# A change to a kernel

A Trainium2 kernel in raw Bass. Each change is traced through the code before it is run; then its result is given, and at the end why.

## The inputs

From the reference program:

~~~python
D_MODEL = 1024
BATCH = 1
SEQ = 256
DEPTH = 2
HEAD_DIM = 64
BLOCK_Q = 128
ROPE_THETA = 10000.0
LN_EPS = 1e-5
N_SB_HEADS = D_MODEL // (2 * HEAD_DIM)
N_DSA_HEADS = D_MODEL // (2 * HEAD_DIM)
N_IDX_HEADS = 4
IDX_DIM = 64
DSA_TOPK_MAX = 256
N_DIFF_HEADS = D_MODEL // (2 * HEAD_DIM)
DIFF_DIM = HEAD_DIM
D_FF = ((-(-8 * D_MODEL // 3)) + 255) // 256 * 256
SB_W = N_SB_HEADS * HEAD_DIM
DSA_W = N_DSA_HEADS * HEAD_DIM
EVEN_SPLITS = (SB_W, SB_W, SB_W, DSA_W, HEAD_DIM, HEAD_DIM, N_IDX_HEADS * IDX_DIM, IDX_DIM, N_IDX_HEADS)
EVEN_IN = sum(EVEN_SPLITS)
EVEN_OUT = SB_W + DSA_W
DIFF_W = N_DIFF_HEADS * 2 * DIFF_DIM
N_EVEN = (DEPTH + 1) // 2
N_ODD = DEPTH // 2
ALPHA = (2 * DEPTH) ** 0.25
BETA = (8 * DEPTH) ** -0.25
F32 = jnp.float32
DEPTH_2 = 1
N_META = 16
HGRN_HEADS = 8
HGRN_EXPAND = 128
HGRN_FDIM = HGRN_HEADS * HGRN_EXPAND
HGRN_VDIM = D_MODEL
HGRN_HEAD_V = HGRN_VDIM // HGRN_HEADS
CONV_DIM = D_MODEL
CONV_WIDTH = 3
D_FF_2 = 2816
FFN_CONV_WIDTH = 3
def setup_inputs(seed=0):
    out = dict(first_inputs(seed))
    for name, value in second_inputs(seed + 1).items():
        if name != "x":
            out[name + "_2"] = value
    return out
def setup_inputs(seed=0):
    import zlib
    import numpy as np
    out = dict(_drawn_inputs(seed))
    spreads = {}
    factors = {'lam_q1': 187.456,
     'lam_k1': 36.576,
     'lam_q2': 8.0,
     'lam_k2': 8.0,
     'subln_g': 8.0,
     'lb_param_2': 8.0,
     'attn_norm_w_2': 2.86,
     'hgrn_norm_w_2': 31.603,
     'ffn_norm_w_2': 13.736,
     'ffn_conv_b_2': 20.764,
     'final_norm_w_2': 21.499}
    for name, (base, spread) in spreads.items():
        noise = np.random.default_rng([zlib.crc32(name.encode()), seed]).standard_normal(out[name].shape)
        drawn = base * np.exp(spread * noise) if base else spread * noise
        out[name] = jnp.asarray(drawn.astype(out[name].dtype))
    for name, factor in factors.items():
        out[name] = (out[name] * factor).astype(out[name].dtype)
    return out
~~~

## The kernel

This version passes the check below. Parts that the changes do not touch are left out, as marked.

~~~python
import math
from contextlib import ExitStack
import numpy as np
import concourse.bass as bass
from concourse import mybir
F32 = mybir.dt.float32
F32R = mybir.dt.float32r
I32 = mybir.dt.int32
ALU = mybir.AluOpType
ACT = mybir.ActivationFunctionType
P = 128
D = 1024
KT = D // P
T1 = 256
META = 16
T2 = META + T1
FF = 2816
FT = FF // P
UNIT = 1024
RAW = 8
SPLIT = 4
LEAD = 3
DEPTH = 2
# ... lines 24 to 31 left out
LEVELS = (64, 32, 16, 8, 4, 2, 1)
ROUND = 1.5 * 2.0 ** 23
SEGMENTS = [
# ... lines 35 to 61 left out
START, SPLIT_UNITS = starts()
MOD_UNITS = SEGMENTS[0][1]
LATE_UNITS = 8
SECTIONS = 6 * DEPTH
SIDE = SECTIONS - 3
# ... lines 67 to 129 left out
def build(nc, weights, side_weights, xT, metaT, vecs, consts, positions, out):
    with ExitStack() as ctx:
        def sb(name, shape, dt=F32, on=ctx):
            return on.enter_context(nc.sbuf_tensor(name, shape, dt))
        def sem(name):
            return ctx.enter_context(nc.semaphore(name))
        raw = sb("raw", [P, RAW, UNIT])
        whi = sb("whi", [P, SPLIT, UNIT], F32R)
        wlo = sb("wlo", [P, SPLIT, UNIT], F32R)
        x = sb("x", [P, KT, T2])
        xa = sb("xa", [P, KT, T1])
        cst = sb("cst", [P, NCST])
        vec = sb("vec", [P, NVEC])
        mods = sb("mods", [P, 2 * 6 * KT])
        small = sb("small", [P, 96])
        affine = sb("affine", [P, 3, 4, KT])
# ... lines 146 to 154 stand in the diff
        meta_pairs = sb("meta_pairs", [META, HEADS, META])
        with ExitStack() as ffn:
            hhi = sb("hhi", [P, KT, T2], F32R, ffn)
            hlo = sb("hlo", [P, KT, T2], F32R, ffn)
            ahi = sb("ahi", [P, FT, T2], F32R, ffn)
            alo = sb("alo", [P, FT, T2], F32R, ffn)
        free_hhi = sb("free_hhi", [P, KT * T2])
        free_hlo = sb("free_hlo", [P, KT * T2])
# ... lines 163 to 180 stand in the diff
        def rec_tok(n):
            return side_conv[0:META, 0:D] if n == 0 else free_hhi[:, D * (n - 1):D * n]
        def state(n):
            return free_hlo[:, D * n:D * n + D]
# ... lines 185 to 188 left out
        load_done = [sem(f"load_done{n}") for n in range(RAW // 2)]
        acc_free = [sem(f"acc_free{n}") for n in range(4)]
        names = """hi_ready lo_ready units_done small_loaded cst_loaded x_loaded pos_loaded act_step dve_step pool_step
            csilu_ready first_used side_loaded0 side_loaded1 side_done side_used mods_done mods_ready affine_ready xa_ready x_norm h_f32 hhi_ready h_ready angles_ready trig_ready
            mean_ready d_ready sq_ready var_ready std_ready vt_mm vt_read rope_mm rope_done
# ... lines 194 to 200 left out
        S = {n: sem(n) for n in names}
        (hi_ready, lo_ready, units_done, small_loaded, cst_loaded, x_loaded, pos_loaded, act_step, dve_step, pool_step,
         csilu_ready, first_used, side_loaded0, side_loaded1, side_done, side_used, mods_done, mods_ready, affine_ready, xa_ready, x_norm, h_f32, hhi_ready, h_ready, angles_ready, trig_ready,
         mean_ready, d_ready, sq_ready, var_ready, std_ready, vt_mm, vt_read, rope_mm, rope_done,
# ... lines 205 to 218 left out
        def lin(i, m, per=8):
            return m if i is None else i * per + m
# ... lines 221 to 226 left out
            def wait(self, back=0):
                self.eng.wait_ge(self.s, lin(self.i, self.n - back, self.per))
        def each(eng, n, fn, head=0, tail=0, steps=None, per=0):
# ... lines 230 to 233 left out
            if rounds:
                first = steps.n if steps else 0
# ... lines 236 to 247 left out
        def unit_loaded(eng, i, m):
            c = (m + MOD_UNITS + (LATE_UNITS if m >= SEG["even"] else 0)) // RAW + 1
            eng.wait_ge(load_done[((m + MOD_UNITS) % RAW) // 2], lin(i, 16 * c, 16))
# ... lines 251 to 265 left out
        SEG = {name: n for name, n, _ in SEGMENTS}
# ... lines 267 to 270 left out
        def _(sp):
            sp.dma_start(vec[:, :], vecs).then_inc(small_loaded, 16)
            sp.dma_start(pos[:, :], positions.partition_broadcast(P)).then_inc(pos_loaded, 16)
            slots = RAW // 2
            def load(s, chunk):
                sp.dma_start(raw[:, 2 * s:2 * s + 2, :].rearrange("p a b -> p (a b)"), weights[chunk])\
                    .then_inc(load_done[s], 16)
# ... lines 278 to 283 left out
            for name, n, kind in SEGMENTS:
                first, split0, _ = START[name]
                chunks = min(n // 2, CHUNKS - slots - first // 2)
                def follow(i, j):
                    if kind == "mod":
                        sp.wait_ge(first_used, lin(i, (MOD_UNITS if name == "late" else 0) + 2 * j + 2))
                    else:
                        sp.wait_ge(lo_ready, lin(i, split0 + 2 * j + 2))
                    load((first // 2 + j) % slots, lin(i, first // 2 + j + slots, slots))
# ... lines 293 to 306 left out
        def _(act):
            st = Steps(act, act_step)
            A = nc.scalar.activation
            def split(i, m):
# ... lines 311 to 313 left out
                A(whi[:, m % SPLIT, :], raw[:, (m + MOD_UNITS) % RAW, :], ACT.Copy).then_inc(hi_ready, 1)
            def prime(seg):
                for m in range(LEAD):
                    split(None, START[seg][1] + m)
# ... lines 318 to 324 stand in the diff
            def copy_hi(H, t):
                for n in range(KT):
                    act.wait_ge(h_f32, 8 * H + n + 1)
                    A(hhi[:, n, 0:t], tile[:, n % 4, 0:t], ACT.Copy).then_inc(hhi_ready, 1)
            def norm(L, t, eps, deviations=True):
                view = x[:, :, T2 - t:T2]
                nc.scalar.preload_act_table_set("natural_log_exp_and_others")
                for half in range(2):
# ... lines 333 to 336 left out
                    elif L == 5:
                        for n in range(4 * half, 4 * half + 4):
                            acc_read(act, None, START["out2"][2] + n)
# ... lines 340 to 343 left out
                    sq = big[:, 0, 4 * half * t:4 * half * t + 4 * t].rearrange("p (k t) -> p k t", k=4)
# ... lines 345 to 362 left out
            act.wait_ge(small_loaded, 32)
            A(small[:, 0:KT], V("c", 0, KT), ACT.Silu).then_inc(csilu_ready, 1)
            act.wait_ge(angles_ready, 1)
            A(trig[:, 0, :], tile[:, 2, 0:T1], ACT.Sin).then_inc(trig_ready, 1)
# ... lines 367 to 374 stand in the diff
                    unit_done(act, i, m0 + j)
                    A(qkv[:, mine(i, j), 0:T1], acc[(a0 + j) % 4][:, 0:T1], ACT.Copy)\
                        .then_inc(acc_free[(a0 + j) % 4], 1)
                segment(seg, unit)
            to_qkv("even")
# ... lines 380 to 390 left out
            for h in range(HEADS):
# ... lines 392 to 394 left out
                e = lev[:, 0, 384 * (h % 2):384 * (h % 2) + 384]
# ... lines 396 to 399 left out
                A(e, e, ACT.Ln, bias=1.0).then_inc(soft_done, 1)
                if h >= 1:
                    stick_weights(h - 1)
                if h >= 3 and h % 2 == 1:
# ... lines 404 to 409 stand in the diff
                    act.wait_ge(idx_mm, 2 * qt + n + 1)
                    A(big[:, qt, 2 * n * w:2 * n * w + 2 * w], acc[2 * qt + n][:, 0:2 * w], ACT.Relu,
                      scale=0.125).then_inc(relu_done, 1)
            def softmax(t0, turns, comps, after):
                for t in range(turns + 3 * comps):
                    if t < turns:
                        w = P * ((t // comps) % 2 + 1)
                        act.wait_ge(s_masked, t0 + t + 1)
                        s = lev[:, 1, 256 * (t % 8):256 * (t % 8) + w]
                        A(s, s, ACT.Exp, bias=small[:, 16 + t % 8:17 + t % 8], scale=-1.0,
                          accum_out=small[:, 24 + t % 8:25 + t % 8]).then_inc(p_exp, 1)
                    g, r = divmod(t - 3 * comps + 1, comps)
                    if g >= 0 and r == 0 and g < 16:
# ... lines 423 to 428 left out
                        A(lev[:, 2, half], turned[g % 2][:, 0:w], ACT.Copy).then_inc(pt_ready, 1)
# ... lines 430 to 438 left out
            def ffn_tiles(seg, f, t):
                _, m0, a0 = START[seg]
# ... lines 441 to 444 left out
                def unit(i, j):
                    k = j // 2
                    if j % 2 == 0:
                        unit_done(act, i, m0 + j)
                        if k >= 2:
                            acc_read(act, i, a0 + j - 3)
                        A(side[:, k % 2, 0:t], acc[(a0 + j) % 4][:, 0:t], ACT.Silu)\
# ... lines 452 to 466 left out
            A(small[:, 52:54], aux[3][:, 0:2], ACT.Exp).then_inc(lam_exp, 1)
# ... lines 468 to 471 left out
            def diff_square(h):
                act.wait_ge(o_copied, h + 1)
                A(big[:, 1, 256 * h:256 * h + 256], big[:, 0, 256 * h:256 * h + 256], ACT.Square).then_inc(o_sq, 1)
# ... lines 475 to 479 left out
            for n in range(6):
# ... lines 481 to 487 left out
                if n >= 2:
                    k = n - 2
                    act.wait_ge(on_f32, k + 1)
                    A(hhi[:, 2 * k:2 * k + 2, 0:T1],
                      big[:, 0, 512 * k:512 * k + 512].rearrange("p (k t) -> p k t", k=2), ACT.Copy).then_inc(o_hi, 1)
# ... lines 493 to 501 left out
            def conv_unit(i, j):
# ... lines 503 to 506 left out
                if r == 0:
                    if k >= 2:
                        acc_read(act, i, a0c + j - 7)
                    A(side[:, k % 2, :], bank[:, 0:T2], ACT.Copy).then_inc(acc_free[(a0c + j) % 4], 1)
# ... lines 511 to 516 left out
            def gate_unit(i, j):
                k, r = divmod(j, 2)
                unit_done(act, i, m0g + j)
                if r == 0:
                    if k >= 2:
                        act.wait_ge(conv_out, 8 + k - 1)
                    A(side[:, k % 2, :], acc[(a0g + j) % 4][:, 0:T2], ACT.Sigmoid).then_inc(sig_ready, 1)
# ... lines 524 to 533 left out
            def qfv_unit(i, j):
                unit_done(act, i, m0q + j)
                b = (a0q + j) % 4
                if j < 8:
# ... lines 538 to 541 left out
                    A(side[:, j % 2, :], acc[b][:, 0:T2], ACT.Sigmoid).then_inc(sig_ready, 1)
# ... lines 543 to 546 left out
                else:
                    A(big[:, 2, (j - 16) * T2:(j - 15) * T2], acc[b][:, 0:T2], ACT.Copy).then_inc(acc_free[b], 1)
# ... lines 549 to 568 left out
            A(small[:, 80:88], G[:, :, META + P - 1], ACT.Exp).then_inc(last_exp, 1)
            for n in range(4):
                act.wait_ge(kd_mm, n + 1)
                rows = META if n < 2 else P
                A(lev[0:rows, 1, 512 * n:512 * n + 512], aux[n][0:rows, :], ACT.Copy).then_inc(kd_read, 1)
# ... lines 574 to 576 left out
            for h in range(HEADS):
                act.wait_ge(out_mm, h + 1)
                A(lev[:, 0, T2 * h:T2 * h + T2], acc[h % 4][:, 0:T2], ACT.Square).then_inc(head_sq, 1)
            for h in range(HEADS + 2):
# ... lines 581 to 585 left out
                if 1 <= h <= HEADS:
                    st.wait(1 if h < HEADS else 0)
                    A(side[:, (h - 1) % 2, :], side[:, (h - 1) % 2, :], ACT.Exp, scale=-0.5).then_inc(head_std, 1)
# ... lines 589 to 591 left out
            segment("out2", lambda i, j: None)
            norm(5, T2, RMS_EPS, False)
            copy_hi(5, T2)
            _, m0f, a0f = START["ffn2"]
            def silu(i, k):
# ... lines 597 to 599 left out
                A(side[:, k % 2, :], conv[:, k % 2, :], ACT.Silu).then_inc(gate_act, 1)
# ... lines 601 to 615 left out
            segment("ffn2", ffn2_unit, head=4)
            high(None, FT - 2)
            high(None, FT - 1)
            segment("down2", lambda i, j: None)
            norm(6, T1, RMS_EPS, False)
        @block.vector
        def _(dve):
            st = Steps(dve, dve_step)
            v = nc.vector
            def split(i, m):
                dve.wait_ge(hi_ready, lin(i, m + 1))
                v.tensor_tensor(wlo[:, m % SPLIT, :], raw[:, (m + MOD_UNITS) % RAW, :], whi[:, m % SPLIT, :].bitcast(F32),
                                ALU.subtract).then_inc(lo_ready, 1)
            def prime(seg):
                for m in range(LEAD):
                    split(None, START[seg][1] + m)
# ... lines 632 to 638 stand in the diff
                    fn(i, j)
                each(dve, SEG[seg], unit, max(head, 4 if m0 == 0 else 0), LEAD if seg in ("even", "down2") else 0, steps, per)
            def low(dst, src, high):
                return v.tensor_tensor(dst, src, high.bitcast(F32), ALU.subtract)
            def add_mods(group, sections, parts):
                dve.wait_ge(mods_done, sections)
                for n, (a, b, one) in enumerate(parts):
                    bias = V("b_mod", a, b - a)
                    ins = v.scalar_tensor_tensor(mods[:, a:b], aux[3][:, a:b], float(one), bias, ALU.add, ALU.add)
                    if n == len(parts) - 1:
                        ins.then_inc(mods_ready, 1)
                dve.wait_ge(mods_ready, group)
# ... lines 651 to 660 left out
            MODULATION = {0: (0, 0), 1: (0, 3), 2: (1, 0), 3: (1, 3)}
            def modulate(H, n):
                layer, s = MODULATION[H]
                v.tensor_scalar(tile[:, n % 4, 0:T1], x[:, n, META:T2], M(layer, s + 1, n), M(layer, s, n),
                                ALU.mult, ALU.add).then_inc(h_f32, 1)
# ... lines 666 to 671 left out
            def prepare_affine(L):
                layer, s_ = MODULATION[L + 1]
                scale, shift = M(layer, s_ + 1, 0, 8), M(layer, s_, 0, 8)
# ... lines 675 to 677 left out
                v.tensor_tensor(affine[:, L, 1, :], affine[:, L, 1, :], shift, ALU.add).then_inc(affine_ready, 1)
# ... lines 679 to 707 left out
            st(v.tensor_scalar(turns, ang, 1.0 / (2 * math.pi), ROUND, ALU.mult, ALU.add))
            st.wait()
            st(v.tensor_scalar(turns, turns, -ROUND, None, ALU.add))
            for part in TWO_PI:
                st.wait()
                st(v.scalar_tensor_tensor(ang, turns, -part, ang, ALU.mult, ALU.add))
# ... lines 714 to 719 left out
            v.tensor_scalar(tile[:, 2, 0:T1], tile[:, 2, 0:T1], -1.0, math.pi / 2, ALU.mult, ALU.add)\
                .then_inc(angles_ready, 1)
            st(v.tensor_tensor(small[:, 72:80], V("lb", 0, KT), V("lb", KT, KT), ALU.max))
            st.wait()
            v.tensor_tensor(small[:, 56:64], V("lb", 0, KT), small[:, 72:80], ALU.subtract)
            v.tensor_tensor(small[:, 64:72], V("lb", KT, KT), small[:, 72:80], ALU.subtract).then_inc(lb_diff, 1)
            dve.wait_ge(lb_exp, 1)
            st(v.tensor_tensor(small[:, 72:80], small[:, 56:64], small[:, 64:72], ALU.add))
            st.wait()
            st(v.reciprocal(small[:, 72:80], small[:, 72:80]))
            st.wait()
            st(v.tensor_tensor(small[:, 56:64], small[:, 56:64], small[:, 72:80], ALU.mult))
            st.wait()
            st(v.tensor_scalar(small[:, 64:72], small[:, 56:64], -1.0, 1.0, ALU.mult, ALU.add))
            st(v.tensor_scalar(small[:, 48:49], V("subln_g"), 1.0 - LAMBDA_INIT, None, ALU.mult))
# ... lines 735 to 738 left out
            st(v.memset(mod_sums[0], 0.0))
            st(v.memset(mod_sums[1], 0.0))
            dve.wait_ge(csilu_ready, 1)
            st.wait()
            for u in range(MOD_UNITS):
                if u % 2 == 0:
                    dve.wait_ge(load_done[(u % RAW) // 2], 16 * (u // RAW + 1))
                if u >= 1:
                    dve.wait_ge(first_used, u)
# ... lines 748 to 773 stand in the diff
                    t_ = qkv[:, tr, 0:T1]
                    src = acc[r_ % 4][:, 256:512] if doubled else t_
                    a, b = big[:, 2, 512 * (r_ % 2):512 * (r_ % 2) + 256], big[:, 2, 512 * (r_ % 2) + 256:512 * (r_ % 2) + 512]
                    st(v.tensor_tensor(a, src, trig[:, 0, :], ALU.mult))
                    st(v.tensor_tensor(b, acc[r_ % 4][:, 0:256], trig[:, 1, :], ALU.mult))
                    st.wait()
                    v.tensor_tensor(t_, a, b, ALU.add).then_inc(rope_done, 1)
            rope(EVEN_ROPE, 0)
            def stick_exponents(h):
                dve.wait_ge(tri_done, h + 1)
                if h >= 2:
                    dve.wait_ge(sb_mm, h - 1)
                v.scalar_tensor_tensor(stick_w[h % 2], acc[h % 3][:, 0:384], 0.0,
                                       C("past_neg", 384), ALU.min, ALU.add).then_inc(xmin_done, 1)
            def out_low(g, n):
                dve.wait_ge(o_hi, g + 1)
                low(hlo[:, g, 0:T1], aux[n % 2][:, 0:T1], hhi[:, g, 0:T1]).then_inc(o_done, 1)
            for h in range(HEADS):
                dve.wait_ge(abs_done, h + 1)
                if h >= 2:
                    dve.wait_ge(tri_done, h - 1)
                s_ = side_conv[:, 384 * (h % 2):384 * (h % 2) + 384]
# ... lines 796 to 801 stand in the diff
                st.wait()
                v.tensor_tensor(s_, s_, C("past", 384), ALU.mult).then_inc(sp_ready, 1)
                if h >= 3 and h % 2 == 1:
# ... lines 805 to 810 stand in the diff
                st(v.tensor_scalar(small[:, 32 + 4 * qt:36 + 4 * qt], wi, 0.5, None, ALU.mult))
            st.wait()
            for n in range(4):
                for qt in range(2):
                    w = P * (qt + 1)
                    dve.wait_ge(relu_done, 2 * qt + n % 2 + 1)
                    sc = lev[:, 0, 256 * qt:256 * qt + w]
                    at_ = (2 * (n % 2) + n // 2) * w
                    rl = big[:, qt, at_:at_ + w]
                    wi = small[:, 32 + 4 * qt + n:33 + 4 * qt + n]
                    if n == 0:
                        st(v.tensor_scalar(sc, rl, wi, None, ALU.mult))
                    else:
                        st.wait(1)
                        st(v.scalar_tensor_tensor(sc, rl, wi, sc, ALU.mult, ALU.add))
            scores = [lev[:, 0, 256 * qt:256 * qt + P * (qt + 1)] for qt in range(2)]
            masks = [C("causal", P * (qt + 1), at=P * (1 - qt)) for qt in range(2)]
            for qt in range(2):
                st.wait(1)
                st(v.tensor_tensor(scores[qt], scores[qt], masks[qt], ALU.add))
            for n in range(TOPK // 8):
                for qt in range(2):
                    st.wait(1)
                    st(v.max(small[:, 40:48] if qt == 0 else small[:, 80:88], scores[qt]))
                for qt in range(2):
                    st.wait(1)
                    best = small[:, 40:48] if qt == 0 else small[:, 80:88]
# ... lines 838 to 841 left out
            for qt in range(2):
                st.wait(1)
                st(v.tensor_tensor(scores[qt], scores[qt], masks[qt], ALU.add))
            st.wait()
            def softmax(t0, turns, comps, mask, after):
                def scale(t):
                    dve.wait_ge(p_exp, t0 + t + 1)
                    inv = small[:, 32 + t % 8:33 + t % 8]
                    st(v.reciprocal(inv, small[:, 24 + t % 8:25 + t % 8]))
                    st.wait()
                    w = P * ((t // comps) % 2 + 1)
                    s = lev[:, 1, 256 * (t % 8):256 * (t % 8) + w]
# ... lines 854 to 857 left out
                    else:
                        st(v.tensor_tensor(inv, inv, small[:, 54:55], ALU.mult))
                        st.wait()
                        first = lev[:, 1, 256 * ((t - 1) % 8):256 * ((t - 1) % 8) + w]
                        v.scalar_tensor_tensor(first, s, inv, first, ALU.mult, ALU.add).then_inc(p_ready, 1)
                base = 0 if comps == 1 else 16
                for t in range(turns + 3 * comps + 1):
                    if t < turns:
# ... lines 866 to 869 left out
                        v.tensor_tensor_reduce(lev[:, 1, 256 * (t % 8):256 * (t % 8) + w], acc[t % 3][:, 0:w],
                                               mask((t // comps) % 2), -0.125, 3e38, ALU.add, ALU.min,
                                               small[:, 16 + t % 8:17 + t % 8]).then_inc(s_masked, 1)
# ... lines 873 to 875 left out
            dve.wait_ge(side_done, 3)
# ... lines 877 to 882 left out
            def residual_wide(seg, L, gate):
                _, m0, a0 = START[seg]
                def unit(i, j):
                    unit_done(dve, i, m0 + j)
                    bank = acc[(a0 + j) % 4]
                    if gate is not None:
                        v.scalar_tensor_tensor(x[:, j, META:T2], bank[:, 0:T1], M(*gate, j), xa[:, j, :],
                                               ALU.mult, ALU.add).then_inc(acc_free[(a0 + j) % 4], 1)
# ... lines 891 to 896 left out
            def residual_deep(seg, L, gate, base):
# ... lines 898 to 901 left out
                for n in range(KT):
# ... lines 903 to 907 left out
                    if gate is not None:
                        v.scalar_tensor_tensor(x[:, n, META:T2], bank[:, 0:T1], M(*gate, n), xa[:, n, :],
                                               ALU.mult, ALU.add).then_inc(y_read, 1)
                    else:
                        v.tensor_tensor(x[:, n, META:T2], bank[:, META:T2], x[:, n, META:T2], ALU.add)\
                            .then_inc(y_read, 1)
            def ffn_tiles(seg, f):
                _, m0, a0 = START[seg]
# ... lines 916 to 919 left out
                def unit(i, j):
# ... lines 921 to 924 left out
                    else:
                        unit_done(dve, i, m0 + j)
# ... lines 927 to 929 left out
                        v.tensor_tensor(tile[:, k % 4, 0:T1], side[:, k % 2, 0:T1], acc[(a0 + j) % 4][:, 0:T1],
                                        ALU.mult).then_inc(acc_free[(a0 + j) % 4], 1)
                segment(seg, unit, head=4)
                low_part(None, FT - 2)
                low_part(None, FT - 1)
            add_mods(2, 6, [(16, 24, 1), (24, 32, 0), (32, 48, 1)])
            prepare_affine(0)
            residual_wide("out0", 0, (0, 2))
            normalize(0)
            ffn_tiles("ffn0", 0)
            add_mods(3, 8, [(48, 56, 0), (56, 64, 1)])
# ... lines 941 to 943 left out
            def rope_tile(i, j):
                t = j - 3
                if i is None and not 0 <= t < 16:
# ... lines 947 to 949 left out
                a, b = (big[:, 2, 512 * (t % 2) + c:512 * (t % 2) + c + 256] for c in (0, 256))
                st(v.tensor_tensor(a, t_, trig[:, 0, :], ALU.mult))
                st(v.tensor_tensor(b, aux[t % 4][:, 0:256], trig[:, 1, :], ALU.mult))
# ... lines 953 to 959 stand in the diff
            dve.wait_ge(lam_exp, 1)
            st(v.tensor_tensor(small[:, 54:55], small[:, 53:54], small[:, 52:53], ALU.subtract))
            st.wait()
            st(v.tensor_scalar(small[:, 54:55], small[:, 54:55], -LAMBDA_INIT, None, ALU.add))
            st.wait()
            def diff_copy(h):
                dve.wait_ge(pv_mm, 16 + 2 * h + 2)
                v.tensor_copy(big[:, 0, 256 * h:256 * h + 256], aux[h % 2][:, 0:T1]).then_inc(o_copied, 1)
            def diff_out(t):
                h, r = divmod(t - 9, 4)
                if r == 0 and 0 <= h < 7:
                    diff_copy(h)
            softmax(16, 32, 2, lambda qt: masks[qt], diff_out)
            diff_copy(7)
            for n in range(4):
                part = slice(512 * n, 512 * n + 512)
                dve.wait_ge(ms_std, n + 1)
                v.scalar_tensor_tensor(big[:, 0, part], big[:, 0, part], small[:, 48:49], big[:, 2, part],
                                       ALU.mult, ALU.mult).then_inc(on_f32, 1)
            for n in range(4):
                dve.wait_ge(o_hi, 8 + n + 1)
                low(hlo[:, 2 * n:2 * n + 2, 0:T1], big[:, 0, 512 * n:512 * n + 512].rearrange("p (k t) -> p k t", k=2),
# ... lines 982 to 987 stand in the diff
            def rms(L, H, w):
                dve.wait_ge(std_ready, L + 1)
                h_tiles(H, T2, lambda n: v.scalar_tensor_tensor(
                    tile[:, n % 4, :], x[:, n, :], V(w, n), rstd[:, :], ALU.mult, ALU.mult).then_inc(h_f32, 1))
            rms(4, 4, "attn_w")
            _, m0c, a0c = START["conv"]
            YB, GA, VT = (big[:, n, :].rearrange("p (k t) -> p k t", k=KT) for n in range(3))
            Q, K, G = (qkv[:, 8 * n:8 * n + 8, :] for n in range(3))
            def convolve(src, dst, w, bias):
                if bias is None:
                    st(v.tensor_scalar(dst, src[:, 2:2 + T2], w(2), None, ALU.mult))
                else:
                    st(v.tensor_scalar(dst, src[:, 2:2 + T2], w(2), bias, ALU.mult, ALU.add))
                st.wait()
                st(v.scalar_tensor_tensor(dst, src[:, 1:1 + T2], w(1), dst, ALU.mult, ALU.add))
                st.wait()
                return v.scalar_tensor_tensor(dst, src[:, 0:T2], w(0), dst, ALU.mult, ALU.add)
            def conv_unit(i, j):
# ... lines 1006 to 1009 left out
                if r == 1:
                    unit_done(dve, i, m0c + j)
                    acc_read(dve, i, a0c + j - 1)
                    v.tensor_tensor(padded[:, k % 2, 2:2 + T2], side[:, k % 2, :], bank[:, 0:T2], ALU.mult)\
# ... lines 1014 to 1016 left out
                    st(convolve(padded[:, k % 2, :], conv[:, k % 2, :],
                                lambda tap: vec[:, at(kk, wcol + KT * tap)], None))
                if r == 2:
                    unit_done(dve, i, m0c + j)
                    st.wait()
                    v.tensor_tensor(conv[:, k % 2, :], conv[:, k % 2, :], bank[:, 0:T2], ALU.mult)\
                        .then_inc(acc_free[b], 1)
                if r == 3:
                    acc_read(dve, i, a0c + j - 1)
                    acc_read(dve, i, a0c + j)
                    v.tensor_tensor(YB[:, kk, :], conv[:, k % 2, :], tile[:, k % 2, :], ALU.mult)\
                        .then_inc(conv_out, 1)
            dve.wait_ge(pads_ready, 1)
            segment("conv", conv_unit, head=8, steps=st, per=6)
# ... lines 1031 to 1046 left out
            def distances(n):
                b = LEVELS[n]
                g, m = level_blocks(n, G), level_blocks(n, level_tiles(n))
                first, second, end = (Ellipsis, slice(0, b)), (Ellipsis, slice(b, 2 * b)), (Ellipsis, slice(b - 1, b))
# ... lines 1051 to 1054 left out
            def qfv_unit(i, j):
                b = (a0q + j) % 4
                if j < 8:
                    unit_done(dve, i, m0q + j)
                    dve.wait_ge(sig_ready, 8 + j + 1)
                    v.tensor_tensor(Q[:, j, :], side[:, j % 2, :], acc[b][:, 0:T2], ALU.mult).then_inc(acc_free[b], 1)
                elif j < 16:
                    k = j - 8
                    acc_read(dve, i, a0q + j)
                    v.tensor_scalar(G[:, k, :], tile[:, j % 2, :], small[:, 64 + k:65 + k], small[:, 56 + k:57 + k],
                                    ALU.mult, ALU.add).then_inc(f_ready, 1)
                    dve.wait_ge(f_ready, k + 1)
                    v.tensor_scalar(K[:, k, :], G[:, k, :], -1.0, 1.0, ALU.mult, ALU.add).then_inc(k_ready, 1)
# ... lines 1068 to 1143 left out
            for h in range(HEADS + 3):
                if h < HEADS:
# ... lines 1146 to 1148 left out
                    v.tensor_tensor(conv[:, h % 2, :], VT[:, h, :], side[:, h % 2, :], ALU.mult).then_inc(head_scaled, 1)
# ... lines 1150 to 1197 left out
        def _(pe):
# ... lines 1199 to 1204 left out
            def wide(seg, t, ready=None, before=0, tiles=1, ahead=None, head=1):
                _, m0, a0 = START[seg]
# ... lines 1207 to 1220 left out
            def deep(seg, f, t):
                _, m0, a_end = START[seg]
# ... lines 1223 to 1236 left out
            def mod_section(s_):
                if s_ < 3:
                    pe.wait_ge(first_used, KT * (s_ + 1))
                else:
                    pe.wait_ge(side_done, s_ - 2)
                for k in range(KT):
                    q = KT * s_ + k
                    ins = mm(aux[3][:, q:q + 1], mod_sums[s_][:, P * k:P * k + P], C("ones", 1), start=True, stop=True)
                ins.then_inc(mods_done, 1)
            def stats(L, t, between=None, deviations=True):
                view = x[:, :, T2 - t:T2]
                if deviations:
                    for n in range(KT):
                        if L in NORM_WIDE:
                            acc_read(pe, None, START[NORM_WIDE[L]][2] + n)
                        else:
                            pe.wait_ge(y_read, 8 * NORM_DEEP[L] + n + 1)
                        ins = mm(aux[0][:, 0:t], C("mean"), view[:, n, :], start=n == 0, stop=n == KT - 1)
                    ins.then_inc(mean_ready, 1)
                if between:
                    between()
                for half in range(2):
                    pe.wait_ge(sq_ready, 2 * L + half + 1)
                    for n in range(4 * half, 4 * half + 4):
                        ins = mm(aux[1][:, 0:t], C("mean"), big[:, 0, n * t:n * t + t], start=n == 0, stop=n == KT - 1)
                ins.then_inc(var_ready, 1)
# ... lines 1263 to 1278 left out
            def rope(items, base):
                for r, (tr, doubled) in enumerate(items):
                    if r >= 4:
                        pe.wait_ge(rope_done, base + r - 3)
# ... lines 1283 to 1298 left out
            def suffix_sums(h):
                pe.wait_ge(sp_ready, h + 1)
                s_ = side_conv[:, 384 * (h % 2):384 * (h % 2) + 384]
                o = acc[h % 3]
                mm(o[:, 0:T1], C("tri"), s_[:, 0:T1], start=False, stop=False, skip_group_check=True)
                mm(o[:, P:T1], C("neg8"), s_[:, T1:384], start=False, stop=False, skip_group_check=True)
                mm(o[:, T1:384], C("tri"), s_[:, T1:384], start=False, stop=True, skip_group_check=True)\
# ... lines 1306 to 1314 left out
                mm(o[:, P:T1], even_tok(1)[:, 64 * h:64 * h + 64], w[:, T1:384], start=False, stop=True,
                   skip_group_check=True).then_inc(sb_mm, 1)
            pe.wait_ge(rope_done, 8)
            pe.wait_ge(vt_read, 3)
# ... lines 1319 to 1326 stand in the diff
                if h >= 1:
                    stick_sum(h - 1)
            stick_sum(HEADS - 1)
            pe.wait_ge(xmin_done, 8)
# ... lines 1331 to 1338 left out
            def softmax(t0, turns, comps, q_k, values, out_bank):
# ... lines 1340 to 1347 left out
                def turn(g):
# ... lines 1349 to 1352 left out
                    for s_ in range(g % 2 + 1):
                        ins = nc.tensor.transpose(turned[g % 2][:, P * s_:P * s_ + P],
                                                  lev[:, 1, 256 * (t % 8) + P * s_:256 * (t % 8) + P * s_ + P], C("ident"))
                    ins.then_inc(tp_mm, 1)
                def weigh(g):
# ... lines 1358 to 1360 left out
                    for s_ in range(n):
                        ins = mm(o, values(g, s_), lev[:, 2, 256 * (g % 2) + P * s_:256 * (g % 2) + P * s_ + P],
                                 start=s_ == 0, stop=s_ == n - 1)
# ... lines 1364 to 1376 left out
                return qkv[p0:p0 + 64, 12 + h // 2, :], qkv[p0:p0 + 64, 16, :]
            def sparse_out(g):
                h, qt = divmod(g, 2)
                if qt == 0 and h % 2 == 0:
# ... lines 1381 to 1386 stand in the diff
            wide("out0", T1, o_done)
            stats(0, T1)
            wide("ffn0", T1, h_ready, 8)
            mod_section(6)
            mod_section(7)
            pe.wait_ge(mods_ready, 3)
            deep("down0", 0, T1)
            stats(1, T1)
            def turn_tile(i, j):
                t = j - 2
                if i is None and not 0 <= t < 16:
                    return
                acc_read(pe, i, START["odd"][2] + t)
                pe.wait_ge(rope_done, lin(i, 8 + t - 3))
# ... lines 1401 to 1407 stand in the diff
            mm(aux[3][:, 0:2], C("ones", rows=64), small[0:64, 50:52], start=True, stop=True).then_inc(lam_sum, 1)
            for a in range(START["odd"][2] + 20, START["odd"][2] + 24):
                acc_read(pe, None, a)
            for n in range(4):
# ... lines 1412 to 1423 left out
            softmax(16, 32, 2, diff_qk, lambda g, s_: diff_tok(s_)[:, P * (g // 2):P * (g // 2) + P], diff_out)
            pe.wait_ge(s_masked, 48)
            for n in range(4):
                pe.wait_ge(o_sq, 2 * n + 2)
# ... lines 1428 to 1434 stand in the diff
            stats(4, T2, None, False)
            wide("conv", T2, h_ready, 32)
            wide("gates", T2)
            wide("qfv", T2)
            VT = big[:, 2, :].rearrange("p (k t) -> p k t", k=KT)
            a0q = START["qfv"][2]
# ... lines 1441 to 1530 left out
        def _(pool):
# ... lines 1532 to 1535 left out
            def sum_section(e, last_chunk):
                total = mod_sums[3 + e]
                for k in range(KT):
# ... lines 1539 to 1549 left out
                    else:
                        ins.then_inc(side_done, 1)
                    if k % 2 == 1 and chunk + 2 <= last_chunk:
                        if k < KT - 1:
                            used.wait()
                        else:
                            pool.wait_ge(side_done, e + 1)
# ... lines 1557 to 1563 left out
            pool.wait_ge(first_used, MOD_UNITS - 2)
# ... lines 1565 to 1569 left out
            nc.gpsimd.tensor_scalar(xa[:, :, :], x[:, :, META:T2], ALPHA, 0.0, ALU.mult, ALU.add).then_inc(xa_ready, 1)
            pool.wait_ge(o_done, 8)
            pool.wait_ge(side_done, 3)
# ... lines 1573 to 1579 left out
            pool.wait_ge(side_done, 6)
# ... lines 1581 to 1590 left out
            for n in range(len(LEVELS)):
                pool.wait_ge(decay_ready, n + 1)
                m, k_ = level_blocks(n, level_tiles(n)), level_blocks(n, qkv[:, 8:16, :])
                first = (Ellipsis, slice(0, LEVELS[n]))
                nc.gpsimd.tensor_tensor(m[first], m[first], k_[first], ALU.mult).then_inc(level_k, 1)
# ... lines 1596 to 1605 left out
def kernel(**inputs):
# ... lines 1607 to 1612 left out
    even = np.concatenate([w_even, np.zeros((D, 20 * P - w_even.shape[1]), np.float32)], 1)
# ... lines 1614 to 1661 left out
~~~

## The check

Each version is built for the chip and then run in the instruction-level simulator with its race detector on. The run must end, and the outputs must be finite and agree with the reference within bounds. A version can fail by a data race, a semaphore race, a deadlock, NaN or inf, wrong values, a read of memory that it has not written, or a refusal by the build. The simulator fills memory that was never written with NaN and refuses most reads of bytes that still belong to an earlier tile.

## Change 1, to the kernel above

~~~diff
--- before.py
+++ after.py
@@ -146,9 +146,9 @@
         pos = sb("pos", [P, T1], I32)
         trig = sb("trig", [P, 2, T1])
         tile = sb("tile", [P, 4, T2])
-        pairs_of = sb("side_conv", [P, 4, T2])
-        side = pairs_of[:, 0:2, :]
-        conv = pairs_of[:, 2:4, :]
+        beside = sb("side_conv", [P, 4, T2])
+        side = beside[:, 0:2, :]
+        conv = beside[:, 2:4, :]
         padded = sb("padded", [P, 2, 2 + T2])
         std = sb("std", [P, T2])
         rstd = sb("rstd", [P, T2])
@@ -163,18 +163,18 @@
         qkv = sb("qkv", [P, 24, T2])
         big = sb("big", [P, 3, KT * T2])
         lev = sb("lev", [P, 3, KT * T2])
+        side_conv = beside[:, :, :].rearrange("p k t -> p (k t)")
         def flat4(a):
             return qkv[:, a:a + 4, :].rearrange("p k t -> p (k t)")[:, 0:D]
         mod_sums = [
             flat4(0), flat4(4),
             big[:, 0, 0:D], big[:, 1, 0:D], flat4(20), lev[:, 0, 1088:1088 + D],
             lev[:, 0, 0:D], lev[:, 0, 1088:1088 + D],
-            big[:, 2, 1088:1088 + D], lev[:, 0, 0:D], lev[:, 0, 1088:1088 + D], big[:, 1, 0:D],
+            big[:, 2, 1088:1088 + D], lev[:, 0, 0:D], lev[:, 0, 1088:1088 + D], side_conv[:, 0:D],
         ]
         mod_ring = [lev[:, 1, 0:2 * D], lev[:, 2, 0:2 * D]]
         def even_tok(n):
             return big[:, n, 1088:1600]
-        side_conv = pairs_of[:, :, :].rearrange("p k t -> p (k t)")
         stick_w = [big[:, n, 1600:1984] for n in range(2)]
         def diff_tok(n):
             return free_hlo[:, D * n:D * n + D]
@@ -318,7 +318,7 @@
             def segment(seg, fn, head=0, steps=None, per=0):
                 m0 = START[seg][1]
                 def unit(i, j):
-                    if i is not None or m0 + j + LEAD < SPLIT_UNITS:
+                    if i is not None or m0 + j + LEAD < (SEG["even"] if seg == "even" else SPLIT_UNITS):
                         split(i, m0 + j + LEAD)
                     fn(i, j)
                 each(act, SEG[seg], unit, max(head, 4 if m0 == 0 else 0), LEAD if seg in ("even", "down2") else 0, steps, per)
@@ -367,8 +367,8 @@
             A(trig[:, 1, :], tile[:, 3, 0:T1], ACT.Sin).then_inc(trig_ready, 1)
             act.wait_ge(lb_diff, 1)
             A(small[:, 56:72], small[:, 56:72], ACT.Exp).then_inc(lb_exp, 1)
+            prime("even")
             copy_hi(0, T1)
-            prime("even")
             def to_qkv(seg):
                 _, m0, a0 = START[seg]
                 def unit(i, j):
@@ -404,6 +404,7 @@
                     stick_out(h // 2 - 1)
             stick_weights(HEADS - 1)
             stick_out(3)
+            prime("out0")
             for qt in range(2):
                 w = P * (qt + 1)
                 for n in range(2):
@@ -632,7 +633,7 @@
             def segment(seg, fn, head=0, steps=None, per=0):
                 m0 = START[seg][1]
                 def unit(i, j):
-                    if i is not None or m0 + j + LEAD < SPLIT_UNITS:
+                    if i is not None or m0 + j + LEAD < (SEG["even"] if seg == "even" else SPLIT_UNITS):
                         if m0 + j + LEAD >= SPLIT:
                             dve.wait_ge(units_done, lin(i, m0 + j + LEAD - SPLIT + 1))
                         split(i, m0 + j + LEAD)
@@ -748,26 +749,22 @@
                 total = mod_sums[u // KT]
                 v.scalar_tensor_tensor(total, raw[:, u % RAW, :], small[:, u % KT:u % KT + 1], total,
                                        ALU.mult, ALU.add).then_inc(first_used, 1)
+            prime("even")
             add_mods(1, 2, [(0, 8, 0), (8, 16, 1)])
             dve.wait_ge(x_loaded, 32)
             dve.wait_ge(trig_ready, 2)
             h_tiles(0, T1, lambda n: modulate(0, n))
-            prime("even")
             nothing = lambda i, j: None
-            def late_sum(i, j):
-                if i is None and j == SEG["even"] - LEAD - 1:
-                    first = START["late"][0]
-                    st(v.memset(mod_sums[2], 0.0))
-                    st.wait()
-                    for k in range(KT):
-                        u = first + k
-                        if k % 2 == 0:
-                            dve.wait_ge(load_done[(u % RAW) // 2], 16 * (u // RAW + 1))
-                        if k >= 1:
-                            dve.wait_ge(first_used, MOD_UNITS + k)
-                        v.scalar_tensor_tensor(mod_sums[2], raw[:, u % RAW, :], small[:, k:k + 1], mod_sums[2],
-                                               ALU.mult, ALU.add).then_inc(first_used, 1)
-            segment("even", late_sum)
+            def late_sum(k):
+                u = START["late"][0] + k
+                if k % 2 == 0:
+                    dve.wait_ge(load_done[(u % RAW) // 2], 16 * (u // RAW + 1))
+                if k >= 1:
+                    dve.wait_ge(first_used, MOD_UNITS + k)
+                v.scalar_tensor_tensor(mod_sums[2], raw[:, u % RAW, :], small[:, k:k + 1], mod_sums[2],
+                                       ALU.mult, ALU.add).then_inc(first_used, 1)
+            segment("even", nothing)
+            st(v.memset(mod_sums[2], 0.0))
             def rope(items, base):
                 for r_, (tr, doubled) in enumerate(items):
                     dve.wait_ge(rope_mm, base + r_ + 1)
@@ -796,6 +793,7 @@
                 st(v.tensor_scalar(s_, acc[h % 3][:, 0:384], 0.125, 0.0, ALU.mult, ALU.max))
                 if h >= 1:
                     stick_exponents(h - 1)
+                late_sum(h)
                 dve.wait_ge(soft_done, h + 1)
                 st.wait()
                 st(v.tensor_tensor(s_, s_, lev[:, 0, 384 * (h % 2):384 * (h % 2) + 384], ALU.add))
@@ -805,6 +803,7 @@
                     out_low(h // 2 - 1, h // 2 - 1)
             stick_exponents(HEADS - 1)
             out_low(3, 3)
+            prime("out0")
             dve.wait_ge(vt_read, 3)
             for qt in range(2):
                 wi = even_tok(2)[:, 256 + 128 * qt + 64:256 + 128 * qt + 68]
@@ -953,7 +952,7 @@
                 st.wait()
                 v.tensor_tensor(t_, a, b, ALU.add).then_inc(rope_done, 1)
             segment("odd", rope_tile, head=3, steps=st, per=16)
-            add_mods(4, 12, [(64, 72, 1), (72, 80, 0), (80, 96, 1)])
+            add_mods(4, 11, [(64, 72, 1), (72, 80, 0), (80, 88, 1)])
             prepare_affine(2)
             v.tensor_tensor(small[0:64, 50:52], vec[0:64, VEC["lam"]:VEC["lam"] + 4:2],
                             vec[0:64, VEC["lam"] + 1:VEC["lam"] + 4:2], ALU.mult).then_inc(lam_prod, 1)
@@ -982,6 +981,7 @@
                     hhi[:, 2 * n:2 * n + 2, 0:T1]).then_inc(o_done, 1)
             residual_wide("out1", 2, (1, 2))
             normalize(2)
+            add_mods(5, 12, [(88, 96, 1)])
             ffn_tiles("ffn1", 1)
             residual_deep("down1", 3, (1, 5), 1)
             normalize(3, last=True)
@@ -1319,8 +1319,8 @@
             logits(0)
             logits(1)
             for h in range(HEADS):
-                if h in (3, 5, 7):
-                    mod_section(2 + (h - 3) // 2)
+                if h in (4, 6):
+                    mod_section(1 + h // 2)
                 suffix_sums(h)
                 if h + 2 < HEADS:
                     logits(h + 2)
@@ -1381,6 +1381,7 @@
                     pe.wait_ge(o_done, 4 + h // 2 - 1)
                 p0 = 64 * (h % 2)
                 return aux[(h // 2) % 2][p0:p0 + 64, P * qt:P * qt + P]
+            mod_section(2)
             mod_section(5)
             pe.wait_ge(relu_done, 4)
             softmax(0, 16, 1, sparse_qk, lambda g, s_: even_tok(2)[:, P * s_ + 64:P * s_ + P], sparse_out)
@@ -1401,7 +1402,7 @@
                 mm(aux[t % 4][:, 0:256], C("rot"), qkv[:, mine(i, t), 0:T1], start=True, stop=True).then_inc(rope_mm, 1)
             wide("odd", T1, h_ready, 16, ahead=turn_tile, head=2)
             pe.wait_ge(rope_done, 24)
-            for s_ in range(8, SECTIONS):
+            for s_ in range(8, SECTIONS - 1):
                 mod_section(s_)
             pe.wait_ge(mods_ready, 4)
             pe.wait_ge(lam_prod, 1)
@@ -1428,7 +1429,7 @@
                 mm(acc[n][:, :], C("mean_v"), big[:, 1, 512 * n:512 * n + 512], start=True, stop=True)\
                     .then_inc(ms_mm, 1)
             wide("out1", T1, o_done, 8, 2)
-            stats(2, T1)
+            stats(2, T1, lambda: mod_section(11))
             wide("ffn1", T1, h_ready, 24)
             deep("down1", 1, T1)
             stats(3, T1)
~~~

### Trace

1. Hunks in order.
- Names: `pairs_of` becomes `beside`; `side_conv` is defined earlier; `mod_sums[11]` moves from `big[:, 1, 0:D]` to `side_conv[:, 0:D]`.
- ACT `segment`: "even" stops splitting at its own last unit (whi, hi_ready).
- ACT: `prime("even")` moves before `copy_hi(0, T1)`.
- ACT: `prime("out0")` after `stick_out(3)`.
- DVE `segment`: the same bound (wlo, lo_ready).
- DVE: `prime("even")` before `add_mods(1, ...)`; `late_sum` becomes one unit per call; the memset of `mod_sums[2]` follows segment "even".
- DVE: `late_sum(h)` in the stick loop (first_used, raw, `mod_sums[2]`).
- DVE: `prime("out0")` after `out_low(3, 3)`.
- DVE: `add_mods(4, 11, ...)` ends at column 88; a new `add_mods(5, 12, [(88, 96, 1)])` follows `normalize(2)`.
- PE: the stick loop runs sections 3 and 4 at h = 4 and 6; section 2 runs just before section 5; section 11 runs inside `stats(2)`.

2. Names and shape. `side_conv` is `beside` viewed as [P, 4*T2] = [P, 1088], and D = 1024 fits. It is defined before `mod_sums` uses it. No allocation grows. This closes.

3. `prime("even")` earlier. ACT splits units 0, 1 and 2, and so needs raw units at MOD_UNITS + m. Their loads wait on `first_used`, which the DVE sum loop raises before its own prime. ACT reaches prime after `lb_diff`, which DVE raises before the sums, and DVE receives `lb_exp` from ACT before ACT primes. DVE prime waits only on `hi_ready`. There is no cycle, and three units occupy three of the four slots.

4. Split bound. `w_even` is padded to 20*P columns, at one unit of 8 k-tiles by 128 columns each, so "even" has 20 units. Prime gives 0 to 2. The straight-line units give j+3 < 20, so j = 16 splits unit 19 and j = 17 to 19 split nothing. The tail of 3 keeps those last three out of the rounds. Later, `prime("out0")` splits `START["out0"][1] + m`, which is 20, 21 and 22 if "late" takes no split numbers, as `LATE_UNITS` in `unit_loaded` implies. No unit is skipped or doubled.

5. Could DVE `prime("out0")` overwrite wlo slots 0 to 2 while PE reads units 16 to 18? It has no `units_done` wait. DVE has already passed `dve.wait_ge(rope_mm, base + r_ + 1)`, raised by matmuls that PE issues after the "even" units. The Trainium skill's TensorE page says matmuls complete in program order, so those reads are over. For whi, the waits in ACT's `split` are left out.

6. Could the late sums starve the loads? Late units sit at 16 + 20 + k = 36 to 43 (with MOD_UNITS = 16, two DVE sections of 8). Unit 36 waits `load_done[2] >= 80`. Those chunks load as `lo_ready` climbs to 20, which "even" reaches without the out0 splits. The sync queue then loads out0 chunks at `first_used` 18, 20, 22 and 24, raised by `late_sum(1)`, (3), (5) and (7), all ahead of either `prime("out0")` being needed. ACT's `stick_out(3)` precedes its prime, so `o_hi` still reaches `out_low(3, 3)`. There is no deadlock here.

7. Zeroing. `st(v.memset(mod_sums[2], 0.0))` precedes `rope`, whose `st.wait()` covers it before `late_sum(0)`. Each k >= 1 waits `first_used` at MOD_UNITS + k, so the same-engine accumulation is ordered.

8. Who uses the bytes of `mod_sums[2]` during its new, longer life? Counting the list: 0 `flat4(0)`, 1 `flat4(4)`, 2 `big[:, 0, 0:D]`, 3 `big[:, 1, 0:D]`, 4 `flat4(20)`, 5 `lev[:, 0, 1088:2112]`. The stick loop uses `even_tok` at 1088:1600 and `stick_w` at 1600:1984, and rope uses plane 2, so these are disjoint. The next writer is ACT's `A(big[:, qt, 2 * n * w:2 * n * w + 2 * w], acc[2 * qt + n][:, 0:2 * w], ACT.Relu, ...)`. For qt = 0, w = 128: n = 0 writes `big[:, 0, 0:256]` and n = 1 writes `big[:, 0, 256:512]`. Both lie in `mod_sums[2]`.

9. Is that write ordered after the PE read? `mod_section(2)` reads `mod_sums[2][:, P*k:P*k+P]` for k = 0 to 7, columns 0 to 1023, as the stationary operand. Formerly it ran at h = 3 (2 + 0), ahead of `stick_sum(HEADS - 1)` and of the index matmuls, so `idx_mm` implied the read was over. Now PE order is: stick loop, `pe.wait_ge(xmin_done, 8)`, the lines left out, the `softmax` definitions, `mod_section(2)`, `mod_section(5)`, `pe.wait_ge(relu_done, 4)`.
The index matmuls must be issued before that last wait, since Relu needs `idx_mm` and PE needs `relu_done`. No matmul stands among the printed statements between `mod_section(2)` and the wait, so they precede `mod_section(2)`.
ACT's only wait in the loop is `act.wait_ge(idx_mm, 2 * qt + n + 1)`; it has none on `mods_done`. The first Relu may start at `idx_mm` = 1, before PE even reaches section 2.

10. Could another wait hold ACT back? `prime("out0")` just before needs loads and hi slots, which depend on `first_used` up to 20 and on earlier units, not on section 2's matmuls. `pe.wait_ge(first_used, 24)` orders the sum before the read only. DVE's `add_mods(2, 6)`, the first reader of this section's result, comes later. Nothing orders PE's read of `big[:, 0, 0:512]` against ACT's Relu write. The overlap is in SBUF. If Relu wins, the section's modulation columns 16 to 23 are wrong too, but the unordered pair comes first.

11. Sections 3 and 4 at h = 4 and 6 read `big[:, 1, 0:D]` and `flat4(20)` before `idx_mm`. Section 5 reads lev columns from 1088, while scores end at 512. These are clear of the Relu writes.

12. Section 11. `prepare_affine(2)` uses mods columns 72 to 88, all given by `add_mods(4, 11, ...)`. Columns 88:96 serve `residual_deep("down1", ..., (1, 5), 1)`, after `add_mods(5, ...)`. PE runs section 11 within `stats(2)`, before `var_ready`, so `mods_done` = 12 arrives. Its sum now sits in `side_conv`, also the ffn0 `side` buffer; the pool's waits before writing it are left out, so that point stays open.

13. Weighing. The load, split and count changes close. The certain fault is the unordered pair in steps 8 to 10: PE `mod_section(2)` reads `big[:, 0, 0:1024]` while ACT Relu writes `big[:, 0, 0:512]` with only `idx_mm` as its gate. No schedule orders it, and it is met before ffn0. The possible `side_conv` conflict comes later. The forecast is a data race reported in the index-score phase.

Verdict before the run: it fails with a data race (chance of passing: 5 in 100).

### Result

The version failed with a data race.

~~~text
RaceCondition: Single-core race (core 0)
WRITE(big) without proper synchronization with prior op READ(big) which is PE instruction #599, but this WRITE is only synchronized with PE instructions through #592.
Prior Instruction I-6214 :  PE Matmult wait:S[first_used]>=24 out=[dt.float32@aux3_set+16:[[512, 128], [1, 1]]] in=[dt.float32@cst_set+1:[[3473, 128], [1, 1]], dt.float32@big_set:[[6528, 128], [1, 128]]] start_tensor_calc=True stop_tensor_calc=True tile_size=(128, 128) tile_position=(0, 0) 
Current Instruction I-957 : ACT Activation wait:S[idx_mm]>=1 out=[dt.float32@big_set:[[6528, 128], [1, 256]]] in=[dt.float32@acc0_set:[[512, 128], [1, 256]], 0, 0.125, 0] func=ActivationFunctionType.Relu  update:S[relu_done]++1
~~~

## Trying a fix

Steps 8 to 10 found this fault: READ(big) is PE #599 of `mod_section(2)`, waiting `first_used` >= 24; WRITE(big) is ACT I-957, the first Relu, gated by `idx_mm` >= 1 and synchronized only through PE #592. The repair can put section 2's reads ahead of the index matmuls.

~~~diff
--- before.py
+++ after.py
@@ -1328,4 +1328,5 @@
                     stick_sum(h - 1)
             stick_sum(HEADS - 1)
+            mod_section(2)
             pe.wait_ge(xmin_done, 8)
             for qt in range(2):
@@ -1382,5 +1383,4 @@
                 p0 = 64 * (h % 2)
                 return aux[(h // 2) % 2][p0:p0 + 64, P * qt:P * qt + P]
-            mod_section(2)
             mod_section(5)
             pe.wait_ge(relu_done, 4)
~~~

Section 2 now precedes the index matmuls, likely all after the `xmin_done` wait, so `idx_mm` >= 1 covers its reads. `late_sum(7)` comes before the exponents that `stick_sum(HEADS - 1)` likely needs, so `first_used` >= 24 adds no cycle. `mods_done` keeps its count and `late_sum` stays in the stick loop. The remaining risk is the sum of section 11 in `side_conv`, whose pool waits are left out and which may still meet the ffn0 use of `side`. Chance of passing: 73 in 100.

The patched version failed with a data race.

~~~text
RaceCondition: Single-core race (core 0)
WRITE(lev) without proper synchronization with prior op READ(lev) which is Pool instruction #187, but this WRITE is only synchronized with Pool instructions through #167.
Prior Instruction I-12053 :  PL TensorTensor wait:S[side_used]>=120 out=[dt.float32@side_conv_set:[[1088, 128], [1, 1024]]] in=[dt.float32@side_conv_set:[[1088, 128], [1, 1024]], dt.float32@lev_set+2176:[[6528, 128], [1, 1024]]] op=AluOpType.add  update:S[side_used]++1
[cut]
~~~

### A second try, on top of the first

The first fault is gone; one it hid now shows. Pool #187 adds `mod_ring[0]` (lev+2176 is `lev[:, 1, 0:D]`) into `side_conv`, so it belongs to section 11. The lev WRITE is synchronized with Pool only through #167. The writer is cut from the message; likely it is DVE's first `s_masked` reduce of `softmax(16, ...)` into `lev[:, 1, ...]`. Formerly `add_mods(4, 12, ...)` waited for PE's section 11, hence for `side_done` 9. The change to `add_mods(4, 11, ...)`, with section 11 moved into `stats(2)`, covers only section 10. A repair must order the ring's last reads before that softmax. A DVE wait at its head does so, and section 11's matmuls can stay late; ACT's Exp and turned copies follow from DVE's writes.

~~~diff
--- before.py
+++ after.py
@@ -969,4 +969,5 @@
                 if r == 0 and 0 <= h < 7:
                     diff_copy(h)
+            dve.wait_ge(side_done, SIDE)
             softmax(16, 32, 2, lambda qt: masks[qt], diff_out)
             diff_copy(7)
~~~

`SIDE` is 9, the count raised by the last add of section 11, so both ring planes are read out before DVE's first masked write and all that follows it. The same count had to arrive before this softmax in the original kernel, and no printed pool line changed, so a deadlock is unlikely. The remaining risks are the cut writer being another instruction, and a use of `side_conv` in left-out lines before `stats(2)`. Chance of passing: 83 in 100.

The patched version passed the check.

The passing run bears out both orderings together; the patched version was not run on a chip. The patch cures both faults. It gives up the late place of section 2's matmuls and any overlap of the second softmax with the last pool sum. An ACT wait for `mods_done` 5 before the first Relu, not tried, might replace the first move. That the index matmuls follow the `xmin_done` wait was a guess at left-out lines. The writer of `lev` is cut from the second message; that it belongs to the second softmax is inferred from the printed code, and the pass agrees with it without naming the writer.

## Why change 1 failed

A write must be ordered after every earlier read of the bytes that it overwrites; the first message reports a write synchronized with PE only through #592, short of the read at #599. In the passing kernel section 2 was issued inside the stick loop, before the index matmuls, so `idx_mm` implied that its reads were over.

The Trainium skill's architecture overview says engines run in parallel and unsynced access to the same memory is a real hazard. A chip could therefore feed Relu output into modulation columns 16 to 19 (not run), since for qt = 0 the Relu writes only columns 0 to 511 of the sum, which are k = 0 to 3.

The second fault follows the same rule. A wait may protect more than the result it names: the wait for all twelve sections also kept the softmax off the pool's ring. Once the count falls, something else must order the next write to the ring after the pool's last read of it.

The trace in hindsight. The forecast was right. Steps 8 to 10 decided it, with the exact pair, byte range and gate. Step 10 is false in one detail: of modulation columns 16 to 23, only 16 to 19 come from the 512 overwritten columns of `mod_sums[2]`. Step 9 inferred the place of the index matmuls from `relu_done`, since their lines are left out; the first message's PE numbers agree with it. Its sentence that no matmul stands between `mod_section(2)` and the wait overlooks those of `mod_section(5)`; none of them is an index matmul, so the inference is unharmed.

Step 13 is false in "The load, split and count changes close". The lowered count in `add_mods(4, 11, ...)` left the pool's ring unprotected, as the run after the first try showed.

Step 12's doubt about `side_conv` was not borne out: the patched version keeps that placement and passed, though the pool's waits that order it are left out.

To carry over. When a read is moved later on its queue, list the next writer of each byte it reads and check that some wait, direct or through other engines, still orders that writer after the read in its new place. When a wait count is lowered, list every buffer the old count also protected, such as a ring filled by another engine.
